# A change to a kernel

A Trainium2 kernel in raw Bass. Each change is traced through the code before it is run; then its result is given, and at the end why.

## The inputs

From the reference program:

~~~python
D_MODEL = 2048
BATCH = 1
SEQ = 256
DEPTH = 1
CHUNK = 64
EPS = 1e-6
RW_HEADS = 16
RW_HEAD_DIM = 64
RW_WIDTH = RW_HEADS * RW_HEAD_DIM
RW_DECAY_RANK = 64
RW_ICL_RANK = 64
RW_GATE_RANK = 160
RW_GN_EPS = 64e-5
RW_SPLITS = (RW_WIDTH, RW_WIDTH, RW_WIDTH, RW_DECAY_RANK, RW_ICL_RANK, RW_GATE_RANK)
RW_IN = 3 * RW_WIDTH + RW_DECAY_RANK + RW_ICL_RANK + RW_GATE_RANK
SA_HEADS = 16
SA_HEAD_DIM = 64
SA_WIDTH = SA_HEADS * SA_HEAD_DIM
SA_SCALE = SA_HEAD_DIM ** -0.5
KV_RANK = 256
IDX_HEADS = 8
IDX_DIM = 64
IDX_SCALE = (IDX_HEADS * IDX_DIM) ** -0.5
TOPK_MAX = 256
Q_BLOCK = 128
REL_BUCKETS = 32
REL_MAX_DIST = 1024
N_BRANCHES = 2
IN_SPLITS = (RW_IN, SA_WIDTH, KV_RANK, IDX_HEADS * IDX_DIM, IDX_DIM, IDX_HEADS, N_BRANCHES * D_MODEL)
IN_TOTAL = RW_IN + SA_WIDTH + KV_RANK + IDX_HEADS * IDX_DIM + IDX_DIM + IDX_HEADS + N_BRANCHES * D_MODEL
PEER_HEADS = 8
PEER_KEYS = 128
PEER_EXPERTS = PEER_KEYS * PEER_KEYS
PEER_QDIM = 256
PEER_HALF = PEER_QDIM // 2
def setup_inputs(seed=0):
    out = dict(first_inputs(seed))
    for name, value in second_inputs(seed + 1).items():
        if name != "x":
            out[name + "_2"] = value
    return out
def setup_inputs(seed=0):
    import zlib
    import numpy as np
    out = dict(_drawn_inputs(seed))
    spreads = {}
    factors = {'ln_x_w': 2.918,
     'kv_norm_g': 3.665,
     'a_out_norm_w_2': 4.53,
     'kv_norm_w_2': 4.888,
     'kv_f_bias_2': 2.699,
     'k_norm_w_2': 8.0,
     'b_norm_w_2': 4.749,
     'b_q_norm_w_2': 8.0,
     'b_out_norm_w_2': 6.084}
    for name, (base, spread) in spreads.items():
        noise = np.random.default_rng([zlib.crc32(name.encode()), seed]).standard_normal(out[name].shape)
        drawn = base * np.exp(spread * noise) if base else spread * noise
        out[name] = __import__('jax').numpy.asarray(drawn.astype(out[name].dtype))
    for name, factor in factors.items():
        out[name] = (out[name] * factor).astype(out[name].dtype)
    return out
~~~

## The kernel

This version passes the check below. Parts that the changes do not touch are left out, as marked.

~~~python
import math
import numpy as np
P = 128
T = 256
NT = T // P
D = 2048
KC = D // P
UNIT = 2048
SLOTS = 4
EPS = 1e-6
NEG = -1e30
TAKEN = -2e30
# ... lines 13 to 24 left out
C_IW = C_KV + 256
C_IK = C_IW + 8
PW = C_KV + 512
SA_SCALE = 64 ** -0.5
IDX_SCALE = (8 * 64) ** -0.5
TOPK = 64
PK = 128
PH = 8
PT = 16
HH = 16
LEV = 7
FSCALE = 128 ** -0.5
STREAM = [("w_in", 19), ("br_b", 2), ("br_a", 2), ("w_out", 4), ("wq", 4), ("u_b", 16), ("u_a", 16), ("v", 32),
          ("a_in", 16), ("a_out", 4), ("kv", 8), ("b_in", 8), ("b_out", 4)]
GROUP = {}
_g = 0
for _n, _k in STREAM:
    GROUP[_n] = _g
    _g += _k
GROUPS = _g
HK = PK // 2
LEAD = 6
def v_expert(p):
    if p < LEAD:
        return False, p
    if p >= 2 * HK - LEAD:
# ... lines 51 to 56 stand in the diff
    large = exact + (np.log(np.maximum(n, 1).astype(np.float32) / np.float32(exact))
                     / np.float32(math.log(1024 / exact)) * np.float32(nb - exact)).astype(np.int32)
    return (rel > 0) * nb + np.where(n < exact, n, np.minimum(large, nb - 1))
def constants():
    u, t = np.meshgrid(np.arange(P), np.arange(P), indexing="ij")
    same = u // CH == t // CH
    f = lambda m: m.astype(np.float32)
    c = {}
    c["ident"] = f(u == t)
    c["strict"] = f(same & (u < t))
    c["incl"] = f(same & (u <= t))
    c["suffix"] = f(same & (u > t))
    c["chunk"] = f(np.arange(P)[:, None] // CH == np.arange(NCH)[None])
    c["iota"] = f(t)
    c["token"] = np.arange(P, 2 * P, dtype=np.float32)[:, None]
    c["anti"] = f(u + t == P - 1)
    c["tri"] = f(u <= t)
    c["ones"] = np.ones((P, P), np.float32)
    p, j, tt = np.meshgrid(np.arange(P), np.arange(8), np.arange(16), indexing="ij")
    c["unit_x"] = f(tt == 8 * (p // 64) + j).reshape(P, P)
    c["offm"] = f(same & (u % CH < 16) & (t % CH >= 16))
    c["blockm"] = f(u // 16 == t // 16)
    c["i2"] = f(np.arange(P)[:, None] % HD == np.arange(HD)[None])
    tg = np.arange(P)[::-1, None, None] + P * np.arange(NT)[None, :, None]
    s = np.arange(T)[None, None]
    c["limit"] = np.where(s // 64 <= tg // 64, 3e38, NEG).astype(np.float32).reshape(P, NT * T)
# ... lines 83 to 99 left out
def build(nc, dram, consts):
# ... lines 101 to 110 left out
    def S(name):
        if name not in sems:
            sems[name] = nc.alloc_semaphore(name)
        return sems[name]
    def older():
        kept = ("landed", "hi", "lo", "unit_used", "psum_free", "prev_in", "gate_out", "mb_out", "L_in", "T_out", "T_in", "X0_in")
# ... lines 117 to 132 left out
    PS = nc.alloc_psum_tensor("PS", (P, 8, 512), F32)
    lo_w = [over(f"lo_w{i}", (P, UNIT), F32R, bump[0] + i * UNIT * 4) for i in range(SLOTS)]
    ring = [sb(f"ring{i}", (P, UNIT)) for i in range(SLOTS)]
# ... lines 136 to 160 left out
    def stream(sp, name):
        g0, n = GROUP[name], dict(STREAM)[name]
# ... lines 163 to 165 left out
        with sp.Fori(g0, g0 + n) as g:
            for s in range(SLOTS):
                sp.wait_ge(S("unit_used"), g * SLOTS + s + 1)
                sp.dma_start(ring[s][:], wst[ds(g * SLOTS + SLOTS + s, 1)].rearrange("a p f -> p (a f)"))\
                    .then_inc(S(f"landed{s}"), 16)
    chunks = [0]
    HALF = UNIT // 2
    def split_hi(a, g, s):
        a.wait_ge(S(f"landed{s}"), g * 16 + 16)
        a.copy(hi_w[s][:, 0:HALF], ring[s][:, 0:HALF]).then_inc(S(f"hi{s}"), 1)
        a.copy(hi_w[s][:, HALF:UNIT], ring[s][:, HALF:UNIT]).then_inc(S(f"hi{s}"), 1)
    def split_lo(v, g, s):
        v.wait_ge(S(f"hi{s}"), g * 2 + 1)
        v.tensor_tensor(lo_w[s][:, 0:HALF], ring[s][:, 0:HALF], hi_w[s][:, 0:HALF].bitcast(F32), ALU.subtract)
        v.wait_ge(S(f"hi{s}"), g * 2 + 2)
        v.tensor_tensor(lo_w[s][:, HALF:UNIT], ring[s][:, HALF:UNIT], hi_w[s][:, HALF:UNIT].bitcast(F32), ALU.subtract)\
            .then_inc(S(f"lo{s}"), 1)
    def dense(t, name, n, kc, a_T, at=0):
        g0 = GROUP[name] + (at if kc == 16 else at // 2)
        n0 = chunks[0]
        def one(j, c, free):
# ... lines 187 to 189 left out
            for q in range(kc // 4):
                slot = q if kc == 16 else 2 * c + q
                g = j * 2 + (g0 + c) if kc == 16 else j + g0
                t.wait_ge(S(f"lo{slot}"), g + 1)
# ... lines 194 to 204 left out
        if n // 2 > 1:
            with t.Fori(1, n // 2) as j:
# ... lines 207 to 210 left out
    def begin(eng, split, name, kc, skip=0):
        for q in range(skip, kc // 4):
            split(eng, GROUP[name], q)
    def evac(eng, split, name, n, kc, tiles, f, at=0, first=True, last=True,
             before=None, after=None, ending=None, free=True, skip=0, lead=0):
        per = kc // 4
        u0 = GROUP[name] * SLOTS + at * per
# ... lines 218 to 240 left out
        if first:
            begin(eng, split, name, kc, skip)
        pairs = n // 2
        looped = pairs - 1 if last and n % 2 == 0 else pairs
        if looped > 1:
            with eng.Fori(0, looped) as j:
                one(j, 0)
                one(j, 1)
        elif looped == 1:
# ... lines 250 to 254 left out
        if n % 2:
            one(pairs, 0, not last)
    def to(dst, off=0):
# ... lines 258 to 333 left out
    UPK, TAIL = slice(0, 65), slice(96, P)
# ... lines 335 to 388 left out
    with nc.Block() as block:
        @block.sync
        def _(sp):
# ... lines 392 to 413 left out
            def gups(hf):
# ... lines 415 to 417 left out
                sp.dma_start(up[TAIL, 0, :], dram["gate_up"][P:P + 32, hf * HC:(hf + 1) * HC]).then_inc(S("gup_in"), 16)
# ... lines 419 to 454 left out
            for c in range(4):
                cs = slice(c * 512, (c + 1) * 512)
                sp.dma_start(x[:, :, cs], x_rows[:, :, cs]).then_inc(S(f"x_in{c}"), 16)
                sp.dma_start(ring[c][:], wst[c]).then_inc(S(f"landed{c}"), 16)
# ... lines 459 to 466 left out
            for u in range(LASTU):
                sp.wait_ge(S("unit_used"), u + 1)
                sp.dma_start(ring[u % SLOTS][:], wst[u + SLOTS]).then_inc(S(f"landed{u % SLOTS}"), 16)
# ... lines 470 to 504 left out
                if u in (74, 76, 80, 82):
                    gate_b((74, 76, 80, 82).index(u))
# ... lines 507 to 509 left out
                if u in (84, 85, 87, 89):
                    mix_back((84, 85, 87, 89).index(u))
            sp.wait_ge(S("x_back"), 16)
        @block.tensor
        def _(t):
            def quarter(u, g):
# ... lines 516 to 519 left out
                elif u < OUT:
# ... lines 521 to 526 left out
                if g == 0:
                    t.wait_ge(S(f"lo{slot}"), u // SLOTS + 1)
# ... lines 529 to 582 left out
            def index(tt):
                t.wait_ge(S("iq_T"), 1)
                t.wait_ge(S("vv_sb"), 2)
                if tt:
                    t.wait_ge(S("idx_relu"), 1)
                w = P * (tt + 1)
                for h in range(8):
                    r = slice(64 * (h % 2), 64 * (h % 2) + 64)
                    at = h // 2 * w
                    bk = (3 if tt and h % 2 == 0 else 5 + (1 - tt) * (h % 2)) + at // 512
                    m = nc.tensor.matmul(PS[:, bk, at % 512:at % 512 + w], iqT[r, h // 2, tt * P:(tt + 1) * P],
                                         ikT[r, 0:w], start=True, stop=True)
                m.then_inc(S("idx_ps"), 1)
# ... lines 596 to 703 left out
            def gates_up(n):
# ... lines 705 to 710 left out
                mm_(PS[:, b, :], zT[TAIL, 0, i, :], up[TAIL, 0, :], start=False, stop=True).then_inc(S("gt_ps"), 1)
            def first(n):
# ... lines 713 to 811 left out
            for u in range(LASTU):
# ... lines 813 to 827 left out
                if b in (11, 12):
                    index(b - 11)
# ... lines 830 to 839 left out
                for g in range(4):
# ... lines 841 to 846 left out
                    if (u, g) in TURN_AT:
                        turn_y(TURN_AT.index((u, g)))
# ... lines 849 to 865 left out
                    for n in due(u, g, 10.25):
                        first(n)
# ... lines 868 to 877 left out
        def _(a):
            hi = lambda u: split_hi(a, u // SLOTS, u % SLOTS)
# ... lines 880 to 978 left out
            hi(0)
            first_chunk(1)
            hi(1)
            hi(2)
            first_chunk(2)
            hi(3)
            first_chunk(3)
            first_squares(0)
            for U in range(1, LASTU + 1):
# ... lines 988 to 995 left out
                if q == 3 and u < WIN:
# ... lines 997 to 999 left out
                    elif m == 1:
                        a.wait_ge(S("bline_out"), 16)
                        arrive(m, iqr, "iq_in")
                    elif m <= 3:
                        arrive(m, qr[m - 2], "q_in")
                    elif m <= 10:
# ... lines 1006 to 1042 left out
                if u == 33:
# ... lines 1044 to 1046 left out
                    a.copy(zT[TAIL, 0], PS[TAIL, 4, 256:512].rearrange("p (t c) -> p t c", t=NT))
# ... lines 1048 to 1050 left out
                if 4 <= u + 3 < OUT + 5:
                    hi(u + 3)
# ... lines 1053 to 1071 left out
                for g in range(4):
# ... lines 1073 to 1100 left out
                    if (U, g) in TURN_AT:
                        turned_y(TURN_AT.index((U, g)))
# ... lines 1103 to 1172 left out
        def _(v):
            lo = lambda u: split_lo(v, u // SLOTS, u % SLOTS)
# ... lines 1175 to 1235 left out
            def shift(m, k):
# ... lines 1237 to 1244 left out
                elif k == 1:
# ... lines 1246 to 1423 left out
            for c in range(4):
                if c:
                    lo(c - 1)
# ... lines 1427 to 1436 left out
            for U in range(1, LASTU + 1):
# ... lines 1438 to 1462 left out
                elif WIN + 5 <= u < OUT and (u - WIN) % 2:
# ... lines 1464 to 1475 left out
                if u + 3 < OUT + 5:
                    lo(u + 3)
# ... lines 1478 to 1544 left out
    O0, N0 = GROUP["w_out"] * SLOTS, chunks[0]
# ... lines 1546 to 1549 left out
    with nc.Block() as block:
        @block.sync
        def _(sp):
            sp.dma_start(gcol[:], dram["norm_ffn_g"]).then_inc(S("wo_gain"), 16)
            for w in range(FIRST, LAST):
                sp.wait_ge(S("unit_used"), O0 + w + 1)
                sp.dma_start(ring[w % SLOTS][:], wst[O0 + w + SLOTS]).then_inc(S(f"landed{w % SLOTS}"), 16)
# ... lines 1557 to 1559 left out
        def _(t):
            def unit(w):
# ... lines 1562 to 1566 left out
                t.wait_ge(S(f"lo{q}"), (O0 + w) // SLOTS + 1)
# ... lines 1568 to 1589 left out
        def _(a):
            hi = lambda w: split_hi(a, (O0 + w) // SLOTS, w % SLOTS)
            for w in (5, 6):
                hi(w)
            for w in range(FIRST, LAST):
# ... lines 1595 to 1599 left out
                if w + SLOTS < LAST + 2:
                    hi(w + SLOTS)
        @block.vector
        def _(v):
            lo = lambda w: split_lo(v, (O0 + w) // SLOTS, w % SLOTS)
# ... lines 1605 to 1620 left out
            for w in (5, 6):
                lo(w)
            v.wait_ge(S("wo_gain"), 16)
            for w in range(FIRST, LAST):
# ... lines 1625 to 1628 left out
                if w + SLOTS < LAST + 2:
                    lo(w + SLOTS)
# ... lines 1631 to 1642 left out
    sc = x[:].rearrange("p t (k n) -> p t k n", n=PK)
# ... lines 1644 to 1665 left out
    AHEAD = 6
    act_b = R3[:].rearrange("p k t -> p (k t)").rearrange("p (s c) -> p s c", s=AHEAD)
    tab_b = both_x[:].rearrange("p a k t -> p (a k t)").bitcast(F32).rearrange("p (t i) -> p t i", i=HK)
    act_dram = scratch("act_dram", (HK, P, T))
    act_cells = bass.AP(act_dram.tensor, 0, [[1, HK * P * T], [1, 1]])
    raw, row_at, cell_at = (over(n, (P, PK), dt, small_at + 8192 + i * PK * 4)
                            for i, (n, dt) in enumerate((("raw", F32), ("row_at", U32), ("cell_at", U32))))
    weight = route[:, 1, 2].rearrange("p h k -> p (h k)")
    one, two = (route[:, 1, k].rearrange("p h k -> p (h k)") for k in range(2))
    rows = {"x0": x[:, 0, :], "h1": lanes(hot1), "h2": lanes(hot2), "g0": GG[:, 0:8, :].rearrange("p i t -> p (i t)")}
    x1 = x[:, 1, :]
    assert XQ == after_r3 + 2 * NT * D * 4
    xq = hot2.rearrange("p a q c -> p (a q c)")
    qjunk = over("qjunk", (P, D), F32, small_at)
    Q0, QN, QF = GROUP["wq"] * SLOTS, 16, 3
    qx_at = lambda i: (i // 4, slice(4 * (i % 4), 4 * (i % 4) + 4))
    XF = (5, 6, 7, 8, 9, 10, 11, 12)
    KEYS_T, KEYS_S = (8, 10, 12), (9, 11, 13)
    fgain = hot1.rearrange("p a q c -> p (a q c)")
    junk = hot2.rearrange("p a q c -> p (a q c)")
    W0, A0 = GROUP["u_b"] * SLOTS, GROUP["a_in"] * SLOTS
    EARLY = 3
    tile = lambda tt: slice(tt * P, (tt + 1) * P)
    NB, NB0 = T // 8, P // 8
    ROUTED, STEADY = 37, 36
    AT = [40 * KC + 364 * j // NB for j in range(NB)]
    AT_UNIT = [at // KC for at in AT]
    at_unit = lambda i: [j for j in range(NB) if AT_UNIT[j] == i]
# ... lines 1694 to 1700 stand in the diff
    adds_v = lambda p: list(range(ADDS_U + ADDS_V * min(p, SPAN_V) // SPAN_V, ADDS_U + ADDS_V * min(p + 1, SPAN_V) // SPAN_V))
    add_tick = {s: i for i in range(HK) for s in adds_u(i)} | {s: HK + p for p in range(VB) for s in adds_v(p)}
    G0_FROM, X0_UNTIL = ADDS_U + 12, PK - 16
    row_of, row_turn, row_before, last = {}, {}, {}, {"x0": -1, "h1": -1, "h2": -1}
    turns = {n: 0 for n in rows}
    for s in range(PK):
        if s == G0_FROM:
            last["g0"] = -1
        if s == X0_UNTIL:
            x0_done = last.pop("x0")
        n = min(last, key=lambda k: (last[k], k != "x0", k))
        turns[n] += 1
        row_of[s], row_turn[s], row_before[s], last[n] = n, turns[n], last[n], s
    fetch_tick = {s: add_tick[row_before[s]] + 1 if row_before[s] >= 0 else (ADD0 if s < 3 else add_tick[s] - 6) for s in range(PK)}
    fetches = lambda tick: [s for s in range(3, PK) if fetch_tick[s] == tick]
    assert all(fetch_tick[s] < add_tick[s] for s in range(3, PK)) and sorted(add_tick) == list(range(PK))
    X0_BACK = add_tick[x0_done] - HK + 3
    CELLS = 32
    with nc.Block() as block:
        @block.sync
        def _(sp):
            def refill(g0, n):
                with sp.Fori(g0, g0 + n) as g:
                    for s in range(SLOTS):
                        sp.wait_ge(S("unit_used"), g * SLOTS + s + 1)
                        sp.dma_start(ring[s][:], wst[ds(g * SLOTS + SLOTS + s, 1)].rearrange("a p f -> p (a f)"))\
                            .then_inc(S(f"landed{s}"), 16)
# ... lines 1728 to 1731 left out
            for w in range(QF, QN):
                sp.wait_ge(S("unit_used"), Q0 + w + 1)
                sp.dma_start(ring[w % SLOTS][:], wst[Q0 + w + SLOTS]).then_inc(S(f"landed{w % SLOTS}"), 16)
            def refill_unit(w):
                g, s = divmod(w, SLOTS)
                sp.wait_ge(S("unit_used"), W0 + w + 1)
                sp.dma_start(ring[s][:], wst[W0 + SLOTS + w]).then_inc(S(f"landed{s}"), 16)
# ... lines 1739 to 1742 left out
            def load_act(k):
                s = k % AHEAD
                sp.dma_start(act_b[:, s, :], act_dram[k][:, 0:P]).then_inc(S(f"act_in{s}"), 16)
            with sp.Fori(0, STEADY // SLOTS) as j:
                for s in range(SLOTS):
                    sp.wait_ge(S("unit_used"), j * SLOTS + (W0 + s + 1))
                    sp.dma_start(ring[s][:], wst[ds(j * SLOTS + (W0 + SLOTS + s), 1)].rearrange("a p f -> p (a f)"))\
                        .then_inc(S(f"landed{s}"), 16)
# ... lines 1751 to 1763 left out
            refill(GROUP["u_a"], 1)
# ... lines 1765 to 1767 left out
            for k in range(AHEAD):
                load_act(k)
            refill(GROUP["u_a"] + 1, HK // SLOTS - 1)
# ... lines 1771 to 1773 left out
            for p in range(VB):
                refill_unit(VB + p)
                sparse, k = v_expert(p)
                if sparse and k + AHEAD < HK:
                    load_act(k + AHEAD)
# ... lines 1779 to 1781 left out
                if p == LAST_A - 4:
                    for dst, name in ((gcol[:], "a_norm_w"), (gcol2[:], "norm_final_w")):
                        sp.dma_start(dst, dram[name]).then_inc(S("xa_col"), 16)
                if p == LAST_A + 1:
                    sp.wait_ge(S("added"), PK)
                    sp.dma_start(fgain[:], bcast("norm_final_g")).then_inc(S("fgain"), 16)
            for u in range(EARLY):
                sp.wait_ge(S("unit_used"), A0 + u + 1)
                sp.dma_start(ring[u][:], wst[A0 + SLOTS + u]).then_inc(S(f"landed{u}"), 16)
        @block.tensor
        def _(t):
            def u_unit(g, s, ua, between=()):
                t.wait_ge(S("gelu_free"), g * 4 + (ua * HK + s + 1))
                t.wait_ge(S(f"lo{s}"), g + (GROUP[("u_b", "u_a")[ua]] + 1))
# ... lines 1796 to 1803 left out
            def burst(j):
                t.wait_ge(S("hot"), j + 1)
                t.wait_ge(S("gated"), j + 1)
                if j >= 2:
                    t.wait_ge(S("G_copy"), j - 1)
                    t.wait_ge(S("staged"), min(j - 1, NB0))
                for q in range(8):
                    m = nc.tensor.matmul(PS[:, 4 + 2 * (j % 2) + q // 4, q % 4 * PK:(q % 4 + 1) * PK], hot1[:, j % 2, q, :], hot2[:, j % 2, q, :],
                                         start=True, stop=True)
                m.then_inc(S("G"), 1)
            def v_products(g, s, tt, c, first=False, last=False):
                for p, (ga, wa) in enumerate(((hi_g, hi_w), (hi_g, lo_w), (lo_g, hi_w))):
                    m = nc.tensor.matmul(PS[:, 4 * tt + c, :], ga[:, s, tt * P:(tt + 1) * P],
                                         wa[s][:, c * 512:(c + 1) * 512], start=first and p == 0, stop=last and p == 2)
                return m
            def v_dense(g, s, first=False, last=False):
                t.wait_ge(S(f"lo{s}"), g + (GROUP["v"] + 1))
                t.wait_ge(S("g_lo"), g * 4 + (s + 1))
                for tt in (1, 0):
                    if first:
                        if tt:
                            t.wait_ge(S("G_copy"), NB)
                            t.wait_ge(S("staged"), NB0)
                        else:
                            t.wait_ge(S("gelu_free"), 2 * HK + 4)
                    for c in range(4):
                        m = v_products(g, s, tt, c, first, last and tt == 1)
# ... lines 1831 to 1836 stand in the diff
                for c in range(4):
                    m = v_products(g, s, 0, c, False, last)
                    if last and c < 3:
                        m.then_inc(S("v_bank"), 1)
                m.then_inc(S("unit_used"), 1)
            def q_unit(w):
                m, q = divmod(w, SLOTS)
                if q == 0 and m >= 2:
                    for tt in range(NT):
                        t.wait_ge(S(f"psum_free{tt}"), chunks[0] + m - 1)
                t.wait_ge(S(f"lo{q}"), (Q0 + w) // SLOTS + 1)
                for tt in range(NT):
                    for k in range(4):
                        kk = q * 4 + k
                        for p, (xa, wa) in enumerate(((hi_q, hi_w), (hi_q, lo_w), (lo_q, hi_w))):
                            mm = nc.tensor.matmul(PS[:, 2 * (m % 2) + tt, :], xa[:, kk, tt * P:(tt + 1) * P], wa[q][:, k * 512:(k + 1) * 512],
                                                  start=(kk == 0 and p == 0), stop=(kk == KC - 1 and p == 2))
                mm.then_inc(S("unit_used"), 1)
            def turn_normed(i):
                tt, r = qx_at(i)
                t.wait_ge(S("xf_normed"), tt + 1)
                if i >= 2:
                    t.wait_ge(S("xf_lo"), i - 1)
                for k in range(4):
                    at = (r.start + k) * P
                    m = nc.tensor.transpose(PS[:, 4 + i % 2, k * P:(k + 1) * P], xq[:, at:at + P], ident[:])
# ... lines 1863 to 1880 left out
            for w in range(QF, QN):
                q_unit(w)
                if w in XF:
                    turn_normed(XF.index(w))
                if w in KEYS_T:
                    turn_queries(KEYS_T.index(w))
                if w in KEYS_S:
                    key_scores(KEYS_S.index(w))
            t.wait_ge(S("xf_lo"), 8)
            for s in range(SLOTS):
                if s % 2 == 0:
                    for tt in range(NT):
                        t.wait_ge(S(f"psum_free{tt}"), chunks[0] + 3 + s // 2)
                u_unit(0, s, 0)
                if s == 0:
                    turn_queries(3)
                if s == 1:
                    key_scores(3)
            with t.Fori(1, STEADY // SLOTS) as g:
                for s in range(SLOTS):
                    u_unit(g, s, 0)
            for i in range(STEADY, HK):
                u_unit(i // 4, i % 4, 0, at_unit(i))
                if i == ROUTED:
                    for tt in range(NT):
                        t.wait_ge(S("route"), tt + 1)
                        for k in range(3):
                            m = nc.tensor.transpose(PS[:, 4 + tt, k * P:(k + 1) * P], route[:, tt, k].rearrange("p h k -> p (h k)"), ident[:])
                        m.then_inc(S("route_ps"), 1)
# ... lines 1910 to 1922 stand in the diff
                    if c >= 2:
                        t.wait_ge(S("xa_lo"), 2 * (c - 2) + tt + 1)
                    for k in range(4 * c, 4 * c + 4):
                        m = nc.tensor.transpose(PS[:, 4 + 2 * (c % 2) + tt, (k % 4) * P:(k % 4 + 1) * P], x[:, tt, k * P:(k + 1) * P], ident[:])
                    m.then_inc(S("xa_turn"), 1)
            def a_unit(u):
                t.wait_ge(S(f"lo{u}"), A0 // SLOTS + 1)
                t.wait_ge(S("xa_lo"), 2 * u + 2)
                for tt in range(NT):
                    for k in range(4):
                        kk = u * 4 + k
                        for p, (xa, wa) in enumerate(((hi_x, hi_w), (hi_x, lo_w), (lo_x, hi_w))):
                            m = nc.tensor.matmul(PS[:, tt, :], xa[:, kk, tile(tt)], wa[u][:, k * 512:(k + 1) * 512],
                                                 start=(kk == 0 and p == 0), stop=False)
                m.then_inc(S("unit_used"), 1)
            turn_next(0)
            turn_next(1)
            a_unit(0)
            turn_next(2)
            turn_next(3)
            a_unit(1)
            a_unit(2)
# ... lines 1945 to 1954 stand in the diff
                if sparse:
                    a.wait_ge(S("gb_mul"), k + 1)
                    a.copy(hi_g[:, p % SLOTS, 0:P], act_b[:, k % AHEAD, :]).then_inc(S("g_hi"), 1)
                else:
                    a.wait_ge(S("gg_mul"), k + 1)
                    a.copy(hi_g[:, p % SLOTS, :], GG[:, k, :]).then_inc(S("g_hi"), 1)
            def gate(j):
                a.wait_ge(S("hot"), j + 1)
                for q in range(8):
                    m = a.mul(hot2[:, j % 2, q, :], hot2[:, j % 2, q, :], R3[:, 2, 8 * j + q:8 * j + q + 1])
                a.drain().then_inc(S("gated"), 1)
            def stage(j):
                if j >= 2:
                    a.wait_ge(S(f"other_out{j % 2}"), 16 * (j // 2))
                a.wait_ge(S("G_copy"), j + 1)
                b = 4 + 2 * (j % 2)
                a.copy(staged[:, j % 2], PS[:, b:b + 2, :].rearrange("p b (n i) -> p (b n) i", i=PK)[:, :, 0:HK])
                a.drain().then_inc(S("staged"), 1)
            def queries(c):
                for tt in range(NT):
                    a.wait_ge(S("pq_ps"), 2 * c + tt + 1)
                    a.copy(qT_[:, 4 * c:4 * c + 4, tt * P:(tt + 1) * P], PS[:, 6 + tt, :].rearrange("p (k c) -> p k c", k=4))\
                        .then_inc(S("pq_sb"), 1)
            def scores_in(c):
                if c == 0:
# ... lines 1980 to 1984 left out
            a.nop().then_inc(S("gelu_free"), 4)
# ... lines 1986 to 1991 left out
            for w in range(QF, QN):
# ... lines 1993 to 1997 left out
                if w in XF:
                    i = XF.index(w)
# ... lines 2000 to 2002 left out
                if w in KEYS_T:
                    queries(KEYS_T.index(w))
                if w in KEYS_S:
                    scores_in(KEYS_S.index(w))
                if 7 <= w + SLOTS < QN:
                    split_hi(a, (Q0 + w + SLOTS) // SLOTS, w % SLOTS)
                elif QN <= w + SLOTS < QN + 3:
                    hi(w + SLOTS - QN)
            queries(3)
            hi(3)
            scores_in(3)
            for w in range(2 * HK):
# ... lines 2015 to 2024 left out
                elif w >= HK + SLOTS:
                    a.wait_ge(S("gg_mul"), w - HK - SLOTS + 1)
                a.wait_ge(S("unit_used"), W0 + w + 1)
                a.activation(act_stage(w), PS[:, w % SLOTS, 0:T], ACT.Gelu).then_inc(S("gelu_free"), 1)
                if w:
                    hi(w + SLOTS - 1)
# ... lines 2031 to 2040 left out
            for p in range(VB):
                if p + 2 < VB:
                    high(p + 2)
                hi(VB + p + SLOTS - 1)
# ... lines 2045 to 2060 left out
            hi(4 * HK + 3)
            for tt in range(NT):
                a.wait_ge(S("x_normed"), tt + 1)
                squares(tt, 1)
        @block.gpsimd
        def _(g):
            def fetch(s):
                n = row_of[s]
                if row_before[s] >= 0:
                    g.wait_ge(S("added"), row_before[s] + 1)
                elif n == "g0":
                    g.wait_ge(S("unit_used"), W0 + VB + LEAD + 2 * (7 - LEAD) + 2)
                elif n in ("h1", "h2"):
                    g.wait_ge(S("G"), NB)
                g.indirect_dma_start(rows[n], None, dram["v_rows"], bass.IndirectOffsetOnAxis(ap=row_at[:, s:s + 1], axis=0),
                                     bounds_check=HK * P - 1, oob_is_err=False).then_inc(S(f"row_{n}"), 16)
            def cell(s):
                g.indirect_dma_start(raw[:, s:s + 1], None, act_cells, bass.IndirectOffsetOnAxis(ap=cell_at[:, s:s + 1], axis=0),
                                     bounds_check=HK * P * T - 1, oob_is_err=False).then_inc(S(f"cells{s // CELLS}"), 16)
            def lo(w):
                split_lo(g, (W0 + w) // SLOTS, w % SLOTS)
            for w in range(HK):
                lo(w)
                if w == 48:
                    g.wait_ge(S("row_at"), 1)
                    fetch(0)
            for s in (1, 2):
# ... lines 2088 to 2112 stand in the diff
                all_ = iota[:].unsqueeze(1).broadcast_to((P, 8, PK))
                if j >= 2:
                    v.wait_ge(S("G"), j - 1)
                v.tensor_tensor(hot2[:, j % 2], all_, wide(1), ALU.is_equal)
                v.tensor_tensor(hot1[:, j % 2], all_, wide(0), ALU.is_equal)
                v.drain().then_inc(S("hot"), 1)
            def copied(j):
                if j == 0:
                    for s in range(SLOTS):
                        v.wait_ge(S(f"act_out{s}"), 16 * (AT_UNIT[0] // SLOTS))
                v.wait_ge(S("G"), j + 1)
                b = 4 + 2 * (j % 2)
                got = PS[:, b:b + 2, :].rearrange("p b (n i) -> p (b n) i", i=PK)
                v.tensor_copy(GG[:].rearrange("p i t -> p t i")[:, 8 * j:8 * j + 8, :], got[:, :, HK:PK])
                v.drain().then_inc(S("G_copy"), 1)
            def places():
                v.tensor_scalar(two, two, float(PK), None, ALU.mult)
                v.drain()
                v.tensor_tensor(one, one, two, ALU.add)
                v.drain()
                v.tensor_scalar(cell_at[:], one, float(T), token[:], ALU.mult, ALU.add)
                v.memset(raw[:], 0.0)
                v.drain()
                v.tensor_copy(row_at[:], one)
                v.drain().then_inc(S("row_at"), 1)
            def weigh(n):
                cs = slice(n * CELLS, n * CELLS + CELLS)
                v.wait_ge(S(f"cells{n}"), 16 * CELLS)
                v.tensor_tensor(weight[:, cs], weight[:, cs], raw[:, cs], ALU.mult)
                v.drain()
            def add_row(s):
                n = row_of[s]
                if s == 0:
                    v.wait_ge(S("x_again"), 16)
                v.wait_ge(S(f"row_{n}"), 16 * row_turn[s])
                v.scalar_tensor_tensor(out=x1, in0=rows[n], scalar=weight[:, s:s + 1], in1=x1, op0=ALU.mult, op1=ALU.add)
                v.drain().then_inc(S("added"), 1)
            def times_a(i):
                v.wait_ge(S("gelu_free"), HK + i + 5)
                v.tensor_tensor(GG[:, i, :], GG[:, i, :], act_stage(HK + i), ALU.mult).then_inc(S("gg_mul"), 1)
            def times_b(k):
                if k == 0:
                    v.wait_ge(S("tab_in"), 16)
                v.wait_ge(S(f"act_in{k % AHEAD}"), 16 * (k // AHEAD) + 16)
                o = act_b[:, k % AHEAD, :]
                v.tensor_tensor(o, o, tab_b[:, :, k], ALU.mult).then_inc(S("gb_mul"), 1)
# ... lines 2159 to 2164 stand in the diff
                split_lo(v, (Q0 + w) // SLOTS, w % SLOTS)
            v.wait_ge(S("xf_sq"), 1)
            v.reciprocal(rstat[:, 4:6], rstat[:, 2:4])
            v.drain().then_inc(S("xf_rstd"), 1)
            for w in range(QF, QN):
                m, q = divmod(w, SLOTS)
                if q == 3:
                    v.wait_ge(S("unit_used"), Q0 + w + 1)
                    v.tensor_scalar(Q[:, 0, m * 512:(m + 1) * 512], PS[:, 2 * (m % 2), :], rstat[:, 4:5], None, ALU.mult)\
                        .then_inc(S("psum_free0"), 1)
                if w in (XF[0] - 2, XF[4] - 1):
                    tt = (XF[0] - 2, XF[4] - 1).index(w)
                    if tt:
                        v.wait_ge(S("xf_turn"), 4)
                    v.tensor_scalar(xq, x[:, tt, :], rstat[:, 4 + tt:5 + tt], None, ALU.mult)
                    v.drain().then_inc(S("xf_normed"), 1)
                if w in XF:
                    i = XF.index(w)
                    tt, r = qx_at(i)
                    cs = slice(tt * P, (tt + 1) * P)
                    v.wait_ge(S("xf_turn"), i + 1)
                    v.tensor_tensor(xT[:, r, cs], PS[:, 4 + i % 2, :].rearrange("p (k c) -> p k c", k=4),
                                    gcol[:, r].unsqueeze(2).broadcast_to((P, 4, P)), ALU.mult).then_inc(S("xf_T"), 1)
                    v.wait_ge(S("xf_hi"), i + 1)
                    v.tensor_tensor(lo_x[:, r, cs], xT[:, r, cs], hi_x[:, r, cs].bitcast(F32), ALU.subtract).then_inc(S("xf_lo"), 1)
# ... lines 2190 to 2225 left out
                    v.tensor_tensor(oneh, ppf[:, c].unsqueeze(3).broadcast_to((P, PH, PT, PT)),
                                    iota[:, 0:PT].unsqueeze(1).unsqueeze(1).broadcast_to((P, PH, PT, PT)), ALU.is_equal)
                    v.drain()
                    v.tensor_tensor(oneh, oneh, i2[:, :, c, :].unsqueeze(2).broadcast_to((P, PH, PT, PT)), ALU.mult)
                    v.drain()
                    v.tensor_reduce(route[:, tt, c], oneh, X, ALU.add)
                v.wait_ge(S("top_exp"), tt + 1)
                v.tensor_reduce(zsum[:, 0, :], route[:, tt, 2], X, ALU.add)
                v.drain()
                v.reciprocal(zsum[:, 1, :], zsum[:, 0, :])
                v.drain()
                v.tensor_tensor(route[:, tt, 2], route[:, tt, 2], zsum[:, 1, :].unsqueeze(2).broadcast_to((P, PH, PT)), ALU.mult)
                v.drain().then_inc(S("route"), 1)
            v.wait_ge(S("R3"), 1)
            build(0)
            build(1)
            places()
            for i in range(ROUTED, HK):
                for j in at_unit(i):
                    copied(j)
                    if j + 2 < NB:
                        build(j + 2)
            lo(HK)
            lo(HK + 1)
            for i in range(HK):
# ... lines 2251 to 2258 stand in the diff
                    v.drain()
                    v.wait_ge(S("other_out0"), 8 * NB0)
                    v.wait_ge(S("other_out1"), 8 * NB0)
                    low(0)
# ... lines 2263 to 2268 stand in the diff
                    v.drain()
                if p + 2 < VB:
# ... lines 2271 to 2276 stand in the diff
                    for c in range(4):
                        v.wait_ge(S("v_bank"), c + 1)
                        o = x1[:, c * 512:(c + 1) * 512]
                        v.tensor_tensor(o, o, PS[:, 4 + c, :], ALU.add).then_inc(S("x_added"), 1)
            v.wait_ge(S("x_again"), 32)
            for c in range(4):
                if c < 3:
                    v.wait_ge(S("v_bank"), 4 + c + 1)
                else:
                    v.wait_ge(S("unit_used"), W0 + 2 * VB)
                o = x[:, 0, c * 512:(c + 1) * 512]
                v.tensor_tensor(o, o, PS[:, c, :], ALU.add).then_inc(S("x_added"), 1)
            v.drain()
            def turned_next(c):
                r = slice(4 * c, 4 * c + 4)
                for tt in range(NT):
                    v.wait_ge(S("xa_turn"), 2 * c + tt + 1)
                    v.tensor_tensor(xT[:, r, tile(tt)], PS[:, 4 + 2 * (c % 2) + tt, :].rearrange("p (k c) -> p k c", k=4),
                                    gcol[:, r].unsqueeze(2).broadcast_to((P, 4, P)), ALU.mult).then_inc(S("xa_T"), 1)
                for tt in range(NT):
                    v.wait_ge(S("xa_hi"), 2 * c + tt + 1)
                    v.tensor_tensor(lo_x[:, r, tile(tt)], xT[:, r, tile(tt)], hi_x[:, r, tile(tt)].bitcast(F32), ALU.subtract)\
                        .then_inc(S("xa_lo"), 1)
            def rstd(tt, k):
                v.wait_ge(S("xa_sq"), 2 * k + tt + 1)
# ... lines 2302 to 2308 left out
            lo(4 * HK + 2)
# ... lines 2310 to 2317 left out
            lo(4 * HK + 3)
# ... lines 2319 to 2373 left out
    U0, N0 = GROUP["a_in"] * SLOTS, chunks[0]
# ... lines 2375 to 2391 left out
    with nc.Block() as block:
        @block.sync
        def _(sp):
# ... lines 2395 to 2397 left out
            for u in range(EARLY, LASTU):
                sp.wait_ge(S("unit_used"), U0 + u + 1)
                sp.dma_start(ring[u % SLOTS][:], wst[U0 + u + SLOTS]).then_inc(S(f"landed{u % SLOTS}"), 16)
# ... lines 2401 to 2407 left out
        def _(t):
            def unit(u):
                m, q = divmod(u, SLOTS)
                t.wait_ge(S(f"lo{q}"), (U0 + u) // SLOTS + 1)
# ... lines 2412 to 2415 left out
                for tt in range(NT):
                    if u == KU:
                        t.wait_ge(S("psum_free1"), N0 + KU // SLOTS - 1)
                    elif q == 0 and 2 * m + tt >= 3:
# ... lines 2420 to 2459 left out
            def weights(n):
# ... lines 2461 to 2465 left out
                at = lambda l, c: PS[c, 5 + l // 4, (l % 4) * P + c.start:(l % 4) * P + c.stop]
                for l in range(top):
                    half = 1 << l
                    late = lambda ap: ap.rearrange("p (b z) -> p b z", z=2 * half)[:, :, half:2 * half]
                    for c in HALVES:
                        nc.tensor.matmul(late(at(l, c)), Ek[:, l, c], late(Eq[:, l, c]), start=True, stop=True)
                nc.tensor.matmul(PS[0:64, 5 + top // 4, (top % 4) * P + 64:(top % 4 + 1) * P], Ek[:, top, 0:64], Eq[:, top, 64:P], start=True, stop=True)
                for c in HALVES:
                    m = nc.tensor.matmul(at(LEV, c), qkT[:, n % 2, 1, c], qkT[:, n % 2, 0, c], start=True, stop=True)
# ... lines 2475 to 2527 left out
        def _(a):
            hi = lambda u: split_hi(a, (U0 + u) // SLOTS, u % SLOTS)
# ... lines 2530 to 2533 left out
            def arrive(m):
# ... lines 2535 to 2541 left out
                elif kind == 1:
# ... lines 2543 to 2547 left out
            def forget(c, k):
# ... lines 2549 to 2557 left out
                elif k == 3:
# ... lines 2559 to 2561 left out
                elif k == 5:
# ... lines 2563 to 2601 left out
            hi(4)
            hi(5)
# ... lines 2604 to 2608 left out
            for u in range(EARLY, LASTU):
# ... lines 2610 to 2627 left out
                if u == EARLY:
                    hi(6)
# ... lines 2630 to 2632 left out
                if u + SLOTS < SPLIT:
                    hi(u + SLOTS)
# ... lines 2635 to 2665 left out
        def _(v):
            both = lambda ap: ap.unsqueeze(1).broadcast_to((P, NT, 512))
            lo = lambda u: split_lo(v, (U0 + u) // SLOTS, u % SLOTS)
            def forget(c, k):
# ... lines 2670 to 2675 left out
                elif k == 2:
# ... lines 2677 to 2682 left out
                elif k == 4:
# ... lines 2684 to 2687 left out
                elif k == 5:
                    v.drain()
                    v.tensor_tensor(kk[:], lu[:], lt[:], ALU.subtract)
                elif k == 6:
# ... lines 2692 to 2714 left out
            def weigh(c):
                v.wait_ge(S(f"row_in{c % 2}"), 16 * (c // 2) + 48)
                for tt in range(NT):
                    for h in range(4 * c, 4 * c + 4):
                        hs_ = slice(h * P, (h + 1) * P)
                        n = tt * HH + h
                        v.scalar_tensor_tensor(out=hq[:, tt, hs_], in0=hq[:, tt, hs_], scalar=hst[:, 2, n:n + 1],
                                               in1=row[c % 2][:, (h - 4 * c) * P:(h - 4 * c + 1) * P], op0=ALU.mult, op1=ALU.mult)
                v.drain().then_inc(S("h_weighed"), 1)
# ... lines 2724 to 2759 left out
            lo(4)
            lo(5)
# ... lines 2762 to 2774 left out
            for u in range(EARLY, LASTU):
# ... lines 2776 to 2789 left out
                if u == 50:
                    rstd(0, 3, 1)
                    weigh(0)
                if u in (52, 56):
                    weigh({52: 1, 56: 2}[u])
                if u == 61:
                    rstd(3, 1, 2)
                    weigh(3)
                if u == EARLY:
                    lo(6)
# ... lines 2800 to 2802 left out
                if u == 51:
                    lo(u - 1 + SLOTS)
                if u + SLOTS < SPLIT and u != 50:
                    lo(u + SLOTS)
# ... lines 2807 to 2838 left out
    KU0, U0, N0 = GROUP["kv"] * SLOTS, GROUP["b_in"] * SLOTS, chunks[0] + 8
# ... lines 2840 to 2852 left out
    with nc.Block() as block:
        @block.sync
        def _(sp):
# ... lines 2856 to 2858 left out
            for w in range(KB, KL):
                sp.wait_ge(S("unit_used"), KU0 + w + 1)
                sp.dma_start(ring[w % SLOTS][:], wst[KU0 + w + SLOTS]).then_inc(S(f"landed{w % SLOTS}"), 16)
# ... lines 2862 to 2873 left out
        def _(t):
            def unit(u):
# ... lines 2876 to 2879 left out
                t.wait_ge(S(f"lo{q}"), (U0 + u) // SLOTS + 1)
# ... lines 2881 to 2937 left out
            def unit_kv(w):
# ... lines 2939 to 2942 left out
                t.wait_ge(S(f"lo{q}"), (KU0 + w) // SLOTS + 1)
# ... lines 2944 to 3005 left out
        def _(a):
            hi = lambda u: split_hi(a, (U0 + u) // SLOTS, u % SLOTS)
# ... lines 3008 to 3090 left out
            for u in range(LASTU):
# ... lines 3092 to 3114 left out
                if u + SLOTS < LASTU:
                    hi(u + SLOTS)
# ... lines 3117 to 3125 left out
        def _(v):
            lo = lambda u: split_lo(v, (U0 + u) // SLOTS, u % SLOTS)
# ... lines 3128 to 3260 left out
            for u in range(LASTU):
# ... lines 3262 to 3280 left out
                if u in FINISH:
                    c = FINISH.index(u)
# ... lines 3283 to 3297 left out
                if u + SLOTS < LASTU:
                    lo(u + SLOTS)
# ... lines 3300 to 3304 left out
def layout(inputs):
# ... lines 3306 to 3310 left out
    u = a["peer_u"][0].reshape(PK, PK, KC, P).transpose(1, 3, 2, 0).reshape(PK, P, UNIT)
    vv = a["peer_v"][0].reshape(PK, PK, D).transpose(1, 0, 2)
    kv = a["kv_w_2"]
    parts = [*(dense_units(m) for m in w_in), dense_units(a["w_branch_dsa"][0]), dense_units(a["w_branch_rwkv"][0]),
             dense_units(a["w_out"][0]), dense_units(a["w_peer_query"][0]), u, *(vv[i if sparse else HK + i][None] for sparse, i in map(v_expert, range(PK)))]
# ... lines 3316 to 3357 left out
~~~

## The check

Each version is built for the chip and then run in the instruction-level simulator with its race detector on. The run must end, and the outputs must be finite and agree with the reference within bounds. A version can fail by a data race, a semaphore race, a deadlock, NaN or inf, wrong values, a read of memory that it has not written, or a refusal by the build. The simulator fills memory that was never written with NaN and refuses most reads of bytes that still belong to an earlier tile. The race detector takes semaphore waits and drains, with what follows from them, as order. Queue order serves between TensorE's matmuls and transposes, except in the row-tile case below; on another engine it does not order a compute instruction's write after an earlier compute instruction's read, whatever the distance. It also counts as data races, when nothing orders them, two engines on one PSUM bank and 32-partition quadrant, reads included; two matmuls from different row tiles of one tiling mode into one bank and quadrant; and two Pool instructions in which different Q7 cores both read or both write the same 16 partitions, the cores being counted from each operand's start partition. A wait on an engine's compute instruction covers its earlier compute instructions. Most reads of SBUF or PSUM bytes last written under another tensor's name are refused, padding included.

## Change 1, to the kernel above

~~~diff
--- before.py
+++ after.py
@@ -51,6 +51,8 @@
         return True, p - HK
     k = (p - LEAD) // 2
     return ((p - LEAD) % 2 == 0, k) if (p - LEAD) % 2 == 0 else (False, LEAD + k)
+def v_whole(p):
+    return v_expert(p)[0] and p % 4 == 0
 def rel_bucket(rel):
     nb, exact = 16, 8
     n = np.abs(rel)
@@ -1694,7 +1696,7 @@
     UA, VB = HK, 2 * HK
     LAST_A, LAST_V = VB - LEAD - 1, VB - 1
     act_stage = lambda w: (act_early if w < AT_UNIT[0] else act_late)[:, w % SLOTS, :]
-    ADD0, ADDS_U = 10, HK - 10
+    ADD0, ADDS_U = 14, HK - 14
     ADDS_V = PK - ADDS_U
     SPAN_V = LAST_A - 2
     adds_u = lambda i: [i - ADD0] if i >= ADD0 else []
@@ -1831,6 +1833,15 @@
                         if last and tt == 1:
                             m.then_inc(S("v_bank"), 1)
                 m.then_inc(S("unit_used"), 1)
+            def v_whole_half(g, s, k, last=False):
+                t.wait_ge(S(f"landed{s}"), g * 16 + (GROUP["v"] * 16 + 16))
+                t.wait_ge(S("g_lo"), g * 4 + (s + 1))
+                for c in range(4):
+                    m = nc.tensor.matmul(PS[:, c, :], act_b[:, k % AHEAD, :], ring[s][:, c * 512:(c + 1) * 512],
+                                         start=False, stop=last)
+                    if last and c < 3:
+                        m.then_inc(S("v_bank"), 1)
+                m.then_inc(S("unit_used"), 1)
             def v_half(g, s, last=False):
                 t.wait_ge(S(f"lo{s}"), g + (GROUP["v"] + 1))
                 t.wait_ge(S("g_lo"), g * 4 + (s + 1))
@@ -1910,13 +1921,20 @@
             with t.Fori(0, HK // SLOTS) as g:
                 for s in range(SLOTS):
                     u_unit(g, s, 1)
+            def v_unit(g, p, **mark):
+                sparse, k = v_expert(p)
+                if v_whole(p):
+                    v_whole_half(g, p % SLOTS, k, **mark)
+                else:
+                    (v_half if sparse else v_dense)(g, p % SLOTS, **mark)
+            ROUND, TAIL = 3 * SLOTS, 3 * SLOTS
             for p in range(2 * SLOTS):
-                (v_half if v_expert(p)[0] else v_dense)(p // SLOTS, p % SLOTS, **({"first": True} if p == 0 else {}))
-            with t.Fori(2, (VB - 2 * SLOTS) // SLOTS) as g:
-                for s in range(SLOTS):
-                    (v_half if v_expert(2 * SLOTS + s)[0] else v_dense)(g, s)
-            for p in range(VB - 2 * SLOTS, VB):
-                (v_half if v_expert(p)[0] else v_dense)(p // SLOTS, p % SLOTS, **({"last": True} if p in (LAST_A, LAST_V) else {}))
+                v_unit(p // SLOTS, p, **({"first": True} if p == 0 else {}))
+            with t.Fori(0, (VB - TAIL - 2 * SLOTS) // ROUND) as n:
+                for i in range(ROUND):
+                    v_unit(n * 3 + (2 + i // SLOTS), 2 * SLOTS + i)
+            for p in range(VB - TAIL, VB):
+                v_unit(p // SLOTS, p, **({"last": True} if p in (LAST_A, LAST_V) else {}))
             def turn_next(c):
                 t.wait_ge(S("x_added"), 4 + c + 1)
                 for tt in range(NT):
@@ -1945,10 +1963,17 @@
         @block.scalar
         def _(a):
             def hi(w):
-                if w < 4 * HK + SLOTS:
+                if VB <= w < 2 * VB and v_whole(w - VB):
+                    a.wait_ge(S(f"landed{w % SLOTS}"), (W0 + w) // SLOTS * 16 + 16)
+                    a.nop().then_inc(S(f"hi{w % SLOTS}"), 2)
+                elif w < 2 * VB + SLOTS:
                     split_hi(a, (W0 + w) // SLOTS, w % SLOTS)
             def high(p):
                 sparse, k = v_expert(p)
+                if v_whole(p):
+                    a.wait_ge(S("unit_used"), W0 + VB + p - 3)
+                    a.nop().then_inc(S("g_hi"), 1)
+                    return
                 if p < SLOTS:
                     a.wait_ge(S("gg_mul"), HK - SLOTS + p + 1)
                 a.wait_ge(S("unit_used"), W0 + VB + p - 3)
@@ -2088,25 +2113,24 @@
                 fetch(s)
             for s in range(SLOTS):
                 g.wait_ge(S(f"act_out{s}"), 16 * (HK // SLOTS))
-            for s in range(2 * CELLS):
+            for s in range(CELLS):
                 cell(s)
-            for i in range(ADD0, HK):
+            for i in range(ADD0 - 2, HK):
                 for s in fetches(i):
                     fetch(s)
-                at = 2 * CELLS + 4 * (i - ADD0)
-                for s in range(at, min(at + 4, PK)):
+                at = CELLS + 2 * (i - ADD0 + 2)
+                for s in range(at, min(at + 2, PK)):
                     cell(s)
-            lo(VB)
-            lo(VB + 2)
             for p in range(VB):
                 for s in fetches(HK + p):
                     fetch(s)
-                if p % 2 and p + SLOTS - 1 < VB:
-                    lo(VB + p + SLOTS - 1)
         @block.vector
         def _(v):
             def lo(w):
-                if HK <= w < VB or VB <= w < 2 * VB and w % 2 or 2 * VB <= w < 2 * VB + SLOTS:
+                if VB <= w < 2 * VB and v_whole(w - VB):
+                    v.wait_ge(S(f"hi{w % SLOTS}"), (W0 + w) // SLOTS * 2 + 2)
+                    v.nop().then_inc(S(f"lo{w % SLOTS}"), 1)
+                elif HK <= w < 2 * VB + SLOTS:
                     split_lo(v, (W0 + w) // SLOTS, w % SLOTS)
             def build(j):
                 wide = lambda k: R3[:, k, 8 * j:8 * j + 8].unsqueeze(2).broadcast_to((P, 8, PK))
@@ -2159,6 +2183,9 @@
             def low(p):
                 sparse, k = v_expert(p)
                 v.wait_ge(S("g_hi"), p + 1)
+                if v_whole(p):
+                    v.nop().then_inc(S("g_lo"), 1)
+                    return
                 src, w = (act_b[:, k % AHEAD, :], P) if sparse else (GG[:, k, :], T)
                 v.tensor_tensor(lo_g[:, p % SLOTS, 0:w], src, hi_g[:, p % SLOTS, 0:w].bitcast(F32), ALU.subtract).then_inc(S("g_lo"), 1)
             for w in (5, 6):
@@ -2251,8 +2278,8 @@
                 lo(HK + i + SLOTS - 2)
                 if i:
                     times_a(i - 1)
-                if i in (9, 12, 36, 38):
-                    weigh((9, 12, 36, 38).index(i))
+                if i in (ADD0 - 1, 36, 52):
+                    weigh((ADD0 - 1, 36, 52).index(i))
                 for s in adds_u(i):
                     add_row(s)
                 if i == HK - 1:
@@ -2263,6 +2290,7 @@
                     low(1)
             times_a(HK - 1)
             v.drain()
+            lo(VB + 2)
             for p in range(VB):
                 if p + 3 < VB and v_expert(p + 3)[0]:
                     times_b(v_expert(p + 3)[1])
@@ -2271,6 +2299,8 @@
                     low(p + 2)
                 if p < VB - 1:
                     lo(VB + p + SLOTS - 1)
+                if p == 5:
+                    weigh(3)
                 for s in adds_v(p):
                     add_row(s)
                 if p == LAST_A + 1:
~~~

### Trace

1. Hunks in order.
 - `v_whole(p)`: true for sparse units with p % 4 == 0.
 - `ADD0, ADDS_U = 14, HK - 14`: moves the row-add schedule (`add_tick`, `fetch_tick`, `G0_FROM`, `X0_BACK`).
 - `v_whole_half`: TensorE reads `act_b` and `ring[s]` directly into banks 0-3; it waits `landed`, `g_lo` and increments `unit_used`.
 - Loop over v units: 8 unrolled, `Fori` of 12-unit rounds, tail of 12.
 - Scalar `hi` and `high`: a nop increments `hi{s}` by 2 or `g_hi` by 1 for whole units.
 - Pool: cell schedule altered, all v-phase `lo` calls removed.
 - Vector `lo`: takes every w from HK to 2*VB+3, nop for whole units. `low`: nop for whole units.
 - Vector `weigh` times moved; `lo(VB + 2)` and `weigh(3)` at p == 5 added.

2. Which units are whole? With LEAD = 6 and HK = 64, `v_expert` gives dense p for 0..5, sparse k=(p-6)/2 for even p in 6..121, dense for odd p there, and sparse p-64 from 122. Whole units are therefore p = 8, 12, ..., 120, 124, all in slot 0. `LAST_A` = 121 is dense and `LAST_V` = 127 is sparse but 127 % 4 = 3, so neither `last` mark reaches `v_whole_half`; units 121 and 127 keep their `v_bank` counts.

3. Does the new `Fori` name the right slots? Trips are (128 - 12 - 8) // 12 = 9, covering p = 8..115; the tail covers 116..127. Trip 0, i=0: g = 2, p = 8, k = 1. Trip 4, i=0: real p = 56, k = 25, 25 % 6 = 1, and the traced k is 1, also slot 1; g = 14 = 56/4. Trip 8, i=11: g = 24+4 = 28, traced p = 19, real p = 115, group 28. Twelve units advance k by 6 = `AHEAD`, so the `act_b` index is static, and parity and p % 4 repeat. All units through 121 follow one pattern, so the loop is consistent. `TAIL` is assigned locally inside `_(t)`; the outer slice `TAIL` is used in the earlier block's function, and no printed line of this function uses it.

4. Are the new operands legal and their bytes written? `act_b` is a view of `R3`, 6 × 128 columns; one slot is [128,128], and `ring` slices are [128,512]. `ring` is float32, as the `hi_w[...].bitcast(F32)` subtraction against it shows; `R3`'s allocation is left out, but float32 DMA and multiply lines use it. A 512-column output is one bank, and `PS[:, c, :]` with c = 0..3 are the banks `v_half` used for tt = 0. `start=False` continues the group that `first` opened at unit 0. The product ring × act equals the three-term sum, so values hold.

5. `ring` arrival. Unit p's group is GROUP["v"] + g, whose fill brings `landed{s}` to (group+1)*16. The wait `g * 16 + (GROUP["v"] * 16 + 16)` is exactly that. A next fill of the slot waits `unit_used` past unit p, which the last matmul increments. Slot reuse closes here.

6. Is `act_b` ordered after `times_b`? The whole branch of `high` returns before `gb_mul` is awaited, so the path must be `g_lo`. `times_b` for unit p is issued at vector tick p-3, ahead of `low(p-1)` in that same tick. Unit p-1 is odd, never whole, so `low(p-1)` is a real tensor_tensor carrying an increment of `g_lo`. TensorE waits `g_lo` >= p+1, which cannot be reached without that increment: the p+1 increments include it. For p = 8: `times_b(1)` at tick 5, then `low(7)`, then the nop at tick 6. For p = 124: `times_b(60)` at tick 121, then `low(123)`, a real op. A wait on an engine's compute instruction covers its earlier compute instructions, so the in-place multiply is ordered before the matmul.

7. Can the nop's increment overtake? The Trainium skill's PSUM page warns that a trailing nop is not a completion signal. The concern is TensorE's wait for unit p-1, `g_lo` >= p, being met by the nop of unit p while `low(p-1)` runs; similarly `g_hi`, where `high(p)`'s nop follows the copy of `high(p-1)`. Between them on Vector stand `lo(VB + p)` with its wait on `hi0`, `add_row` drains on ticks that have one, and the wait on `g_hi`. On ticks without an add (for example p=2, where 50+234//119 equals 50+156//119) no drain is printed. So the order rests on nops updating semaphores in engine order. The check says a wait on an engine's compute instruction covers its earlier compute instructions, which favours order; this stays a residual risk rather than a demonstrated fault.

8. Does anything overwrite `act_b` too soon? Sync runs `refill_unit(VB + p)`, which waits `unit_used` >= W0+VB+p+1, then `load_act(k + AHEAD)`. The matmuls of unit p have ended, so TensorE's new read is closed by that wait.

9. Semaphore counts of skipped splits. `split_hi` gives `hi{s}` two, the nop gives 2; vector `lo` waits group*2+2 and gives `lo{s}` one. `v_whole_half` does not wait `lo0`, but later units in slot 0 after p=124 are a_in units waiting `lo0` at A0's count, which needs all earlier ones. Counts agree.

10. `lo` coverage. Pool runs w = 0..63. Vector runs HK, HK+1, then HK+i+2 for i = 0..63, ending at VB+1; then `lo(VB + 2)`; then VB+3 .. VB+129; then 4*HK+2 and +3. No gap or repeat. Does `lo(VB)` at i = 62 deadlock? It needs `hi(128)`, issued by Scalar at w = 125, where `gg_mul` >= 58 is awaited; Vector has done `times_a(60)`, so 61. `lo(VB + 2)` needs `hi(130)` at w = 127, and `times_a(63)` has already required `gelu_free` 132, that activation. No cycle.

11. Row schedule. u adds are s = 0..49 at i = 14..63. v adds: 78 over `SPAN_V` = 119 ticks, s = 50 at p = 1, s = 127 at p = 118. First reuse: s = 3 fetched at tick 15, added at 17. `G0_FROM` = 62 is added at p = 19 and fetched at 13, after `unit_used` W0+VB+10; dense expert 7 is unit 9, so rows 0..7 of `GG` are free. Sync's wait `added` >= PK at p = 122 follows p = 118.

12. Cells and weights. Pool issues 0..31, then from i = 12 cells 32+2*(i-12): 32,33 first, 126,127 at i = 59, none after. Each group still gets 32 increments of 16. `weigh(0)` at 13 precedes add 0 at 14; `weigh(1)` at 36 precedes s = 32 at 46 and its cells are issued by Pool tick 27; `weigh(2)` at 52 uses cells issued by tick 43, before s = 64 near p = 22; `weigh(3)` at p = 5 uses cells issued by tick 59, far before s = 96. Pool's waits at those ticks concern adds already behind Vector, so nothing circles.

13. Pool's removed `lo` calls carried waits on `hi{s}`; the fetches keep their own `added`, `unit_used` and `G` waits, so no order is lost.

14. Weighing: no certain fault appears in the printed lines. The one possible fault is a semaphore race through the nops of step 7. The riskiest new access is TensorE's direct read of `act_b`, closed by `t.wait_ge(S("g_lo"), g * 4 + (s + 1))` through the real `low(p-1)`. The forecast is a pass.

Verdict before the run: it passes the check (chance of passing: 77 in 100).

### Result

The version failed with a semaphore race.

~~~text
SemaphoreRace: Activation (I-13718) increments semaphore 157:g_hi from 8 to 9 and is not ordered after DVE (I-16951)'s wait for it >= 6, which can be met by Activation (I-13702) (incremented it to 6) and also by this update: on hardware the wait may pass after either.
~~~

## Trying a fix

Step 7 found it. The message's 8-to-9 update is `high(8)`'s nop; DVE's wait for 6 is `low(5)`'s, counted by `high(5)`'s copy. Nothing orders nop after copy. A drain carrying the increment supplies that order; `low`'s `g_lo` nop has the same slip and gets one.

~~~diff
--- before.py
+++ after.py
@@ -1973,5 +1973,5 @@
                 if v_whole(p):
                     a.wait_ge(S("unit_used"), W0 + VB + p - 3)
-                    a.nop().then_inc(S("g_hi"), 1)
+                    a.drain().then_inc(S("g_hi"), 1)
                     return
                 if p < SLOTS:
@@ -2185,5 +2185,5 @@
                 v.wait_ge(S("g_hi"), p + 1)
                 if v_whole(p):
-                    v.nop().then_inc(S("g_lo"), 1)
+                    v.drain().then_inc(S("g_lo"), 1)
                     return
                 src, w = (act_b[:, k % AHEAD, :], P) if sparse else (GG[:, k, :], T)
~~~

Each drain completes after the copies or subtractions that gave the earlier counts, so its update cannot meet an older wait first; all counts stay the same. The remaining nops on `hi0` and `lo0` follow `landed0`, hence the previous slot-0 unit's `unit_used`, which closes their older waits. No wait is added, so no deadlock arises. The risk left is a second fault in the direct `act_b` read or the moved row schedule. Chance of passing: 82 in 100.

The patched version passed the check.

The run passed: the reported `g_hi` race is gone and no other fault showed; the patched version was not run on a chip. The patch cures the fault and keeps the whole-unit design. Activation and Vector now wait for their earlier work at each whole unit. Both drains ran together, so the one on `g_lo` is not proven alone. "No wait is added" holds of semaphore waits only.

## Why change 1 failed

The Trainium skill's PSUM page gives the deciding rule: a nop is handled by the sequencer, which waits only until earlier instructions are dispatched, so its increment is no completion signal. Before the change every `high(p)` incremented `g_hi` from a copy, behind the earlier copies in the same queue. By that page the same early increment can occur on a chip; none was run.

The trace in hindsight. Step 7 went wrong. It had the right lines, including that "`high(p)`'s nop follows the copy of `high(p-1)`", and cited the warning on trailing nops. It then argued that "a wait on an engine's compute instruction covers its earlier compute instructions, which favours order". That treated the nop as an engine instruction completing after the copies, which the cited page denies. It also asked only about Vector's surroundings and left Activation's own wait untraced.

Recounting `a.wait_ge(S("unit_used"), W0 + VB + p - 3)` for p = 8 gives units 0 to 4. That leaves copies 5, 6 and 7 uncovered, while `low` waits on bare counts.

On Vector, the drain in `weigh(3)` at tick 5 covers `low(7)`, but tick 17 has no add, so before the patch no drain stood between `low(19)` and the nop of `low(20)`. Step 7's "On ticks without an add" no drain "is printed" is too broad: tick 5 has the drain of `weigh(3)`, and a `v.drain()` follows each `times_b`. At tick 17 that drain comes ahead of `low(19)`, so it does not cover it.

Step 9 checked only that totals match and said "Counts agree", which does not ask which increments can make up a total. Step 14 then ranked the fault as merely possible and forecast a pass. Step 4's "equals the three-term sum" is too strong: the three products leave out `lo_g` times `lo_w`, so the direct product agrees only closely, and the patched run's values stayed within bounds. The counts of steps 2, 3, 10, 11 and 12 stand on recount. Where the previous slot-0 unit is itself whole, TensorE does not wait on `lo0`. Vector's older wait on `hi0` is then closed because `low(p)` comes after `lo(VB + p)` on Vector, and the unit's matmuls wait for the `g_lo` count that `low(p)` completes.

To carry over. When a skipped piece of work is replaced by a nop that keeps a semaphore's count, check each older wait on that semaphore. The nop's increment is safe if it is ordered after that wait, as on `hi0`, or after the increments that the wait counted. If neither holds, it can stand in for an increment whose engine instruction is still in flight. A drain on the engine that makes those increments gives the second order.
